# A change to a kernel

A Trainium2 kernel in raw Bass. Each change is traced through the code before it is run; then its result is given, and at the end why.

## The inputs

From the reference program:

~~~python
D_MODEL = 1024
BATCH = 1
SEQ = 512
DEPTH = 2
N_EVEN = (DEPTH + 1) // 2
N_ODD = DEPTH // 2
HGRN_HEADS = 4
HGRN_DK = 128
HGRN_DV = 128
HGRN_QK_WIDTH = HGRN_HEADS * HGRN_DK
HGRN_V_WIDTH = HGRN_HEADS * HGRN_DV
HGRN_CHUNK = 32
S5_WIDTH = D_MODEL // 2
S5_GROUP = 16
S5_GROUPS = S5_WIDTH // S5_GROUP
S5_STATE = 64
EVEN_PROJ = 2 * HGRN_QK_WIDTH + 2 * HGRN_V_WIDTH + S5_WIDTH
EVEN_MIX = HGRN_V_WIDTH + S5_WIDTH
GDN_HEADS = 8
GDN_DK = 128
GDN_DV = 128
GDN_QK = GDN_HEADS * GDN_DK
GDN_V = GDN_HEADS * GDN_DV
GDN_CONV = 4
GDN_CHUNK = 64
ODD_PROJ = 2 * GDN_QK + 2 * GDN_V + 2 * GDN_HEADS
PEER_HEADS = 8
PEER_NKEYS = 128
PEER_EXPERTS = PEER_NKEYS * PEER_NKEYS
PEER_DKEY = 256
PEER_DHALF = PEER_DKEY // 2
PEER_TOPK = 16
PEER_BLOCK = 128
RMS_EPS = 1e-6
L2_EPS = 1e-6
kernel_name = 'hybrid_hgrn2_s5_gdn_peer'
~~~

The reference program's inputs, by name, type and shape:

~~~text
x: float32 [1, 512, 1024]
norm_mix_w: float32 [2, 1024]
norm_ffn_w: float32 [2, 1024]
norm_out_w: float32 [1024]
ev_in_w: float32 [1, 1024, 2560]
ev_out_w: float32 [1, 1024, 1024]
hgrn_lb: float32 [2, 512]
hgrn_gn_w: float32 [1, 128]
s5_a_re: float32 [1, 32, 64]
s5_a_im: float32 [1, 32, 64]
s5_log_dt: float32 [1, 32]
s5_b_re: float32 [1, 32, 64, 16]
s5_b_im: float32 [1, 32, 64, 16]
s5_c_re: float32 [1, 32, 16, 64]
s5_c_im: float32 [1, 32, 16, 64]
s5_d: float32 [1, 32, 16]
s5_glu_w: float32 [1, 512, 512]
od_in_w: float32 [1, 1024, 4112]
od_out_w: float32 [1, 1024, 1024]
gdn_conv_w: float32 [1, 4, 3072]
gdn_a_log: float32 [1, 8]
gdn_dt_bias: float32 [1, 8]
gdn_gn_w: float32 [1, 128]
peer_wq: float32 [2, 1024, 2048]
peer_sub_keys: float32 [2, 2, 128, 128]
peer_u: float32 [2, 16384, 1024]
peer_v: float32 [2, 16384, 1024]
~~~

## The kernel

This version passes the check below. Parts that the changes do not touch are left out, as marked.

~~~python
import math
from contextlib import ExitStack
import concourse.bass as bass
from concourse import mybir
F32 = mybir.dt.float32
I32 = mybir.dt.int32
U32 = mybir.dt.uint32
ALU = mybir.AluOpType
ACT = mybir.ActivationFunctionType
AX = mybir.AxisListType
P = 128
D = 1024
T = 512
DC = D // P
TT = T // P
# ... lines 16 to 20 left out
PH = 8
NK = 128
TOPK = 16
E = NK * NK
EPS = 1e-6
HGRN_SCALE = 128 ** -0.5
GDN_SCALE = 128 ** -0.5
TWO_PI_HI = 6.28125
# ... lines 29 to 36 stand in the diff
ROUTE_SLOT = 11
NSLOT = 4
SMALL = [("norm_w", 5 * DC), ("s5_are", ST), ("s5_aim", ST), ("s5_ldt", ST), ("s5_d", 4),
# ... lines 40 to 47 left out
class Chain:
    def __init__(self, eng, sem):
        self.eng, self.sem, self.base, self.k = eng, sem, 0, 0
    def link(self, ins):
        self.k += 1
        ins.then_inc(self.sem, 1)
        self.eng.wait_ge(self.sem, self.base + self.k)
# ... lines 55 to 61 stand in the diff
    return head_in_at(1, hd) + 5 if g else (-139, -132, -112, -100)[hd]
def state_at(g, st):
# ... lines 64 to 86 left out
def front_step(p):
# ... lines 88 to 103 stand in the diff
    todo = []
# ... lines 105 to 121 left out
    todo.sort()
    return todo
WROUND = [int(x[0] // TOPK) for x in weight_order()]
# ... lines 125 to 138 stand in the diff
    return [x[1:] for x in todo]
SIDE = {x: n for n, x in enumerate(side_order())}
SIDE_MM = {}
_n = 0
for _x in SIDE:
# ... lines 144 to 147 left out
class Paced:
    def __init__(self, start, steps):
        self.start, self.steps, self.due = start, steps, start
    def upto(self, now):
# ... lines 152 to 158 stand in the diff
            return ctx.enter_context(nc.sbuf_tensor(name, shape, dt))
        def sem(name):
            return ctx.enter_context(nc.semaphore(name))
        h = sb("h", [P, DC, T])
        wring = sb("wring", [P, NSLOT, DC, P])
        scr = sb("scr", [P, 4, T])
        consts = sb("consts", [P, NSMALL])
        ident = sb("ident", [P, P])
        mean_d = sb("mean_d", [P, P])
        mean_h = sb("mean_h", [P, P])
        ones = sb("ones", [P, P])
        maskc = sb("maskc", [P, P])
        mask32 = sb("mask32", [P, P])
# ... lines 172 to 178 stand in the diff
        ps += [ctx.enter_context(nc.psum_tensor(f"ps{i}", [P, T], F32)) for i in range(4, 8)]
        def region(at, *shape):
            n = 1
            for x in shape:
                n *= x
            assert at + n <= ARENA, (at, n)
            v = arena[:, at:at + n]
            if len(shape) == 2:
                return v.rearrange("p (a b) -> p a b", a=shape[0])
            if len(shape) == 3:
                return v.rearrange("p (a b c) -> p a b c", a=shape[0], b=shape[1])
            return v
# ... lines 191 to 256 left out
            return arena[:, at:at + 258].rearrange("p (w t) -> p w t", w=2)
# ... lines 258 to 274 stand in the diff
        kbT, qdT, vb, invT, negA, inv, lmT, xs, kbe, ktail = (region(31256 + T * i, T) for i in range(10))
        zT = region(36376, GH, GT)
        gstate = region(38424, GH, P)
        maskl = region(39448, 2, 7, P)
        vnew = region(41240, 2, P)
        hsq = [[region(40200 + T * i, T) for i in range(4)], [region(26112 + T * i, T) for i in range(4)],
# ... lines 281 to 288 stand in the diff
        z_w = [region(28160 + D * c, DC, P) for c in range(DC)]
# ... lines 290 to 297 stand in the diff
        def raw_in(i):
# ... lines 299 to 303 left out
        def tl(j):
            return slice(P * j, P * j + P)
        def own_tokens(gi):
            return slice(GT * (gi % 2), GT * (gi % 2) + GT)
        def rcol(i, n, dt=F32):
            return cols[:, i:i + n].bitcast(dt) if dt is not F32 else cols[:, i:i + n]
# ... lines 310 to 313 left out
        sel_a, sel_b = rcol(192, TOPK, U32), rcol(208, TOPK, U32)
        pos_a, pos_b = rcol(224, TOPK), rcol(240, TOPK)
        exp_a, exp_b = rcol(256, TOPK), rcol(272, TOPK)
# ... lines 317 to 326 stand in the diff
            "z_done", "bc_mm", "kb_ready", "gq_exp", "qd_ready", "msk_mm", "lm_exp", "kk_mm", "negA_ready",
            "eye_ready", "ktr_mm", "kt_ready", "vtr_mm", "vb_ready", "qk_mm", "att_ready", "x_mm", "xs_copied",
# ... lines 329 to 337 stand in the diff
            "dve_own", "act_own", "pool_own", "s5_theta", "s5_trig_exp", "s5_ctab", "s5_bu", "s5_xy",
            "s5_pr", "s5_y", "ab_ready", "ab_tr", "baw_ready", "k0_mm", "k0_ready", "s5_ysum", "s5_gelu", "s5_glu", "s5_sig", "mixu_ready",
            "lb_ready", "hg_f", "hg_q", "hg_ln", "hg_cum", "hg_exp", "hg_qk", "hg_kd", "hg_v", "hg_g",
# ... lines 341 to 348 stand in the diff
            return tab_t[:, i, 0:ST * w].rearrange("p (a b) -> p a b", a=ST)
        @block.sync
        def _(sp):
            sp.dma_start(consts[:, :], small).then_inc(s["small_loaded"], 16)
            sp.dma_start(h[:, :, own_tokens(0)], xT[:, :, own_tokens(0)]).then_inc(x_loaded[0], 16)
            def load(n):
# ... lines 355 to 357 left out
                sp.dma_start(wring[:, n % NSLOT, :, :], wall[WEIGHTS[n][2]]).then_inc(w_arrived[n % NSLOT], 16)
            for n in range(NSLOT):
                load(n)
            sp.dma_start(bw, s5_b).then_inc(s["bc_loaded"], 16)
            sp.dma_start(bT, s5_bt).then_inc(s["bc_loaded"], 16)
            sp.dma_start(cw[:, 0:2], s5_c).then_inc(s["bc_loaded"], 16)
            sp.dma_start(h[:, :, own_tokens(1)], xT[:, :, own_tokens(1)]).then_inc(x_loaded[1], 16)
            sp.dma_start(glu_w2[0], glu_w).then_inc(s["glu_loaded"], 16)
            for c in range(4):
                sp.dma_start(first_w[c], wall[20 + c]).then_inc(s["first_w"], 16)
            for n in range(NSLOT, len(WEIGHTS)):
                if n == 14:
                    sp.wait_ge(s["k0_ready"], 1)
                    for c in range(4, DC):
                        sp.dma_start(first_w[c], wall[20 + c]).then_inc(s["first_w"], 16)
                if WROUND[n] < 0:
                    load(n)
            def store(t):
                sp.wait_ge(s["tile_normed"], t - 1)
                sp.dma_start(out[:, :, P * (t - TT):P * (t - TT) + P], ysq).then_inc(s["out_stored"], 16)
            def load_z(chunks):
                for c in chunks:
                    sp.dma_start(z_w[c], wall[68 + c]).then_inc(s["z_loaded"], 16)
            for r in range(ROUNDS + 1):
# ... lines 382 to 392 left out
                if r == 7:
                    sp.wait_ge(s["e_mm"], 40)
                    sp.dma_start(glu_w2[1], glu_w).then_inc(s["glu_loaded"], 16)
                for n in range(NSLOT, len(WEIGHTS)):
                    if WROUND[n] == r:
                        load(n)
                t = (r - 10) // PH
                if r >= 42 and (r - 10) % PH == 0:
                    store(t)
            store(2 * TT - 1)
            sp.wait_ge(s["out_stored"], 16 * TT)
        @block.gpsimd
        def _(pool):
# ... lines 406 to 417 left out
            row = scr[:, 0, 0:P].bitcast(I32)
            col = scr[:, 0, P:2 * P].bitcast(I32)
# ... lines 420 to 452 stand in the diff
                    pool.wait_ge(s["xn_ready"], 2)
# ... lines 454 to 463 stand in the diff
                for k in range(DC):
# ... lines 465 to 475 left out
            def weights(stream, count, half, o, rhs, first=True):
                n = WSLOT[stream, count]
                if half == 0:
                    pe.wait_ge(w_arrived[n % NSLOT], 16 * (n // NSLOT + 1))
                for k in range(4 * half, 4 * half + 4):
                    mm = pe.matmul(o, wring[:, n % NSLOT, k, :], rhs[k], start=(first and k == 0),
                                   stop=(k == DC - 1), skip_group_check=True)
                if half:
                    mm.then_inc(s[stream], 1)
            side = ps[7]
            def side_free(key):
                if SIDE[key]:
                    pe.wait_ge(s["side_done"], SIDE[key])
            def query(gi, q, c):
                if c == 0:
                    side_free(("q", gi, q))
                    pe.wait_ge(s["xn_ready"], gi + 1)
# ... lines 493 to 495 left out
            def scores(gi, q):
# ... lines 497 to 500 left out
                mm.then_inc(s["side_mm"], 1)
            def to_rows(t, i):
                side_free(("x", t, i))
                if t == 0:
# ... lines 505 to 537 stand in the diff
            def finish(t, i):
                side_free(("hy", t, i))
                if i == 0:
                    pe.wait_ge(s["y_copied"], t + 1)
                if i < 2:
                    for k in range(4 * i, 4 * i + 4):
                        pe.matmul(side[:, tl(k % 4)], ycur[:, tl(k)], ident[:, :], start=(k % 4 == 0), stop=False,
                                  skip_group_check=True)
                        mm = pe.matmul(side[:, tl(k % 4)], ident[:, :], h[:, k, tl(t % TT)], start=False,
                                       stop=(k % 4 == 3), skip_group_check=True)
                else:
                    for k in range(DC):
                        mm = pe.matmul(side[:, 0:P], mean_d[:, :], ysq[:, k, :], start=(k == 0), stop=(k == DC - 1))
                mm.then_inc(s["side_mm"], 1)
# ... lines 552 to 580 left out
            def states(g):
# ... lines 582 to 611 left out
                def read_out(last):
# ... lines 613 to 615 left out
                    if group[0] % 4 == 0:
# ... lines 617 to 619 left out
                        pe.matmul(ps[3][:, 0:P], k0[:, q, :], by_pairs(q)[:, 0, :], start=True, stop=False,
                                  skip_group_check=True)
# ... lines 622 to 657 left out
            def head(g, hd):
# ... lines 659 to 664 left out
                for t in range(2):
                    mm = pe.matmul(b0[:, tl(t)], head_ke(g, hd)[:, tl(t)], Q[:, tl(t)], start=(t == 0), stop=(t == 1),
                                   skip_group_check=True)
# ... lines 668 to 836 left out
            def back(m, p):
# ... lines 838 to 874 left out
                for l in range(7):
# ... lines 876 to 881 left out
                    for j in range(4):
                        mm = pe.matmul(ps[2][:, tl(j)], negA[:, tl(j)], inv[:, tl(j)], start=(j == 0), stop=(j == 3),
                                       skip_group_check=True)
# ... lines 885 to 910 left out
                for j in range(4):
                    mm = pe.matmul(ps[3][:, tl(j)], kbe[:, tl(j)], invT[:, tl(j)], start=(j == 0), stop=(j == 3),
                                   skip_group_check=True)
                mm.then_inc(s["kc_mm"], 1)
                pe.wait_ge(s["vb_ready"], n + 1)
                for t in range(2):
# ... lines 917 to 924 left out
                    for e in range(2):
                        j = 2 * e + t
                        mm = pe.matmul(ps[2][:, tl(e)], invT[:, tl(j)], vb[:, tl(j)], start=True, stop=not state,
                                       skip_group_check=True)
# ... lines 929 to 949 left out
                    if t == 0 or m == 0:
                        for e in range(2):
                            j = 2 * e + t
                            mm = pe.matmul(ps[2][:, tl(2 + e)], ktail[:, tl(j)], vnew[:, e, :], start=True, stop=True,
                                           skip_group_check=True)
# ... lines 955 to 981 left out
            paced = [Paced(proj_at(g, ("u", 0)), u_rows(g)) for g in range(2)]
# ... lines 983 to 1002 left out
            first_rows(1, 1, range(2))
# ... lines 1004 to 1030 stand in the diff
                    for c in range(2):
                        if now - 1.5 * c in queries:
# ... lines 1033 to 1045 stand in the diff
        def _(act):
            own = Chain(act, s["act_own"])
            def squares(g):
                act.wait_ge(x_loaded[g], 16)
# ... lines 1050 to 1074 left out
            side = ps[7]
            def mark(ins):
                own.k += 1
                ins.then_inc(own.sem, 1)
            def settled():
                act.wait_ge(own.sem, own.base + own.k)
            def query(gi, q):
                act.wait_ge(s["q_mm"], (PH * gi + q) * 2 + 2)
                act.activation(pq, side[:, :].rearrange("p (c t) -> p c t", c=2), ACT.Copy).then_inc(s["side_done"], 1)
            def scores(gi, q):
                act.wait_ge(s["side_mm"], SIDE_MM["sc", gi, q])
                if gi:
                    act.wait_ge(s["ids_ready"], 2 * PH * (gi - 1) + PH + q + 1)
                act.activation(sc.rearrange("p (t g) k -> p t g k", t=2)[:, :, q, :],
# ... lines 1089 to 1112 stand in the diff
                    act.wait_ge(s["out_stored"], 16 * (t - TT))
                for i in range(2):
                    m = act.activation(ycur[:, T * i:T * i + T], ps[4 + i][:, :], ACT.Copy)
                m.then_inc(s["y_copied"], 1)
            def finish(t, i):
                act.wait_ge(s["side_mm"], SIDE_MM["hy", t, i])
                if i < 2:
                    src = side[:, :].rearrange("p (k t) -> p k t", k=4)
                    act.activation(h[:, 4 * i:4 * i + 4, tl(t % TT)], src, ACT.Copy)
                    act.activation(ysq[:, 4 * i:4 * i + 4, :], src, ACT.Square).then_inc(s["side_done"], 1)
                else:
                    if t >= 2:
                        act.wait_ge(s["tile_normed"], (1, 1, 2, 2, 3, 4)[t - 2])
                    root = trt[:, tl(t % 2)]
                    act.activation(root, side[:, 0:P], ACT.Ln, bias=eps_col).then_inc(s["side_done"], 1)
                    act.wait_ge(s["side_done"], SIDE["hy", t, i] + 1)
                    act.activation(root, root, ACT.Exp, scale=-0.5).then_inc(s["tile_root"], 1)
            def decay_rate():
                act.activation(na, small_in("ab")[:, 0:GH], ACT.Exp).then_inc(s["s5_trig_exp"], 1)
            def u_rows(g):
                for i in range(4):
                    yield proj_at(g, ("u", i)) - proj_at(g, ("u", 0)) + 3
                    act.wait_ge(s["e_mm"], PROJ_N[g, ("u", i)] + 1)
                    act.activation(uT[:, i, :], u_bank(g, i), ACT.Copy).then_inc(s["u_ready"], 1)
            def pair_weights():
                for i in range(2):
                    act.wait_ge(s["ab_tr"], i + 1)
                    act.activation(baw[:, i], ps[(2, 7)[i]][:, :].rearrange("p (q t) -> p q t", q=4),
                                   ACT.Copy).then_inc(s["baw_ready"], 1)
                yield 0
            def head_in(g, hd):
                n = 4 * g + hd
                b0, b1 = head_banks(g, hd)
                lo = slice(0, GT)
# ... lines 1147 to 1165 left out
            def head(g, hd):
# ... lines 1167 to 1169 left out
                lo = slice(0, GT)
# ... lines 1171 to 1361 left out
            paced = [Paced(proj_at(g, ("u", 0)), u_rows(g)) for g in range(2)]
# ... lines 1363 to 1371 left out
            for x in range(-360, 0):
                for part in paced:
                    part.upto(x / 2)
# ... lines 1375 to 1382 stand in the diff
            first_scores(1)
# ... lines 1384 to 1396 stand in the diff
                        finish(done, (2.5, 3.5, 5).index(k))
                    if k == 7.5 and r + 1 < ROUNDS:
                        soft(r + 1)
                    now = TOPK * r + k
                    if now - 3.5 in queries:
# ... lines 1402 to 1411 stand in the diff
                        part.upto(TOPK * r + k)
            y_rows(2 * TT - 1)
            for i in range(3):
                finish(2 * TT - 1, i)
        @block.vector
        def _(dve):
            own = Chain(dve, s["dve_own"])
            link = own.link
            tt, ts = dve.tensor_tensor, dve.tensor_scalar
            stt = dve.scalar_tensor_tensor
# ... lines 1422 to 1424 left out
            row = scr[:, 0, 0:P].bitcast(U32)
# ... lines 1426 to 1456 left out
            link(ts(t0, t0, -ROUND, None, ALU.add))
            link(stt(t1, t0, -TWO_PI_HI, th, ALU.mult, ALU.add))
            link(stt(t1, t0, -TWO_PI_LO, t1, ALU.mult, ALU.add))
# ... lines 1460 to 1473 stand in the diff
            link(tt(lbv, le[:, 0], lbm, ALU.mult))
            link(ts(oml, lbv, -1.0, 1.0, ALU.mult, ALU.add))
            ts(noml, oml, -1.0, None, ALU.mult).then_inc(s["lb_ready"], 1)
# ... lines 1477 to 1686 left out
            def mark(ins):
                own.k += 1
                ins.then_inc(own.sem, 1)
            def settled():
                dve.wait_ge(own.sem, own.base + own.k)
            def route(g):
# ... lines 1693 to 1727 left out
                dve.max(sel_v[:, 8:16], cand).then_inc(s["soft_in"], 1)
                yield
                dve.wait_ge(s["soft_in"], g + 1)
# ... lines 1731 to 1752 left out
                settled()
                for at, _, dst, _ in both:
                    m = dve.tensor_reduce(dst, at, AX.X, ALU.add)
# ... lines 1756 to 1799 stand in the diff
                if t < TT:
                    m, n, root, src, dst = t // 2, 2, trt, h[:, :, own_tokens(t // 2)], hm
                    if m:
                        dve.wait_ge(s["z_mm"], 8)
                else:
                    n, root, src, dst = 4, trt[:, tl(t % 2)], h[:, :, tl(t % TT)], ysq
                for i in range(4):
                    m = norm_apply(n, root, src, dst, (2 * i, 2 * i + 1))
                    if i < 3:
                        yield 7 + i
                m.then_inc(s["tile_normed"], 1)
            def masks():
                at = [zT[:, i // 2, P * (i % 2):P * (i % 2) + P] for i in range(7)]
                row, col, xr, sh = (x.bitcast(U32) for x in at[0:4])
# ... lines 1814 to 1937 left out
            def out_rows(gi):
                z = out_step(gi)
                for i in range(4):
                    yield 2 * z * i + z + 2
                    dve.wait_ge(s["o_mm"], 8 * gi + 2 * i - 6)
                    x = h[:, 2 * i:2 * i + 2, own_tokens(gi)]
                    tt(x, x, heads2(ps[i % 2][:, :]), ALU.add).then_inc(s["out_added"], 1)
# ... lines 1945 to 1947 left out
                dve.wait_ge(s["side_done"], SIDE["x", 2 * gi - 1, 1] + 1)
# ... lines 1949 to 1952 left out
                mm.then_inc(s["xn_ready"], 1)
            paced = [Paced(state_at(g, 0), states(g)) for g in range(2)]
            paced += [Paced(head_at(g, hd), head(g, hd)) for g in range(2) for hd in range(HG)]
            paced += [Paced(mixed_at(g), glu(g)) for g in range(2)]
            paced += [Paced(15 * TOPK + 2, masks())]
            paced += [Paced(TOPK * (PH * t + 9), tile_done(t)) for t in (1, 3, 4, 5, 6)]
            paced += [Paced(first_at(m), gates_in(m)) for m in range(2)]
            paced += [Paced(z_at(m, 0), z_in(m)) for m in range(1)]
            paced += [Paced(back_at(m, p), back(m, p)) for m in range(2) for p in range(4)]
            paced += [Paced(front_at(m, p), front(m, p)) for m in range(2) for p in range(4)]
            paced += [Paced(out_at(gi), out_rows(gi)) for gi in range(1, 4)]
            for x in range(-360, 0):
                for part in paced:
                    part.upto(x / 2)
            first_added(0)
# ... lines 1968 to 2002 stand in the diff
                pass
def host_layout(i):
# ... lines 2005 to 2009 left out
    def rows(w, c):
# ... lines 2011 to 2014 left out
    wall = np.concatenate([chunks(w) for w in (ev, f["ev_out_w"][0], f["peer_wq"][0], od[:, 0:4096],
# ... lines 2016 to 2039 left out
    }
    small = np.concatenate([parts[n].reshape(P, w) for n, w in SMALL], axis=1)
# ... lines 2042 to 2048 stand in the diff
    import concourse.bacc as bacc
    from concourse.bass_utils import run_bass_kernel_spmd
# ... lines 2051 to 2059 left out
~~~

## The check

Each version is built for the chip and then run in the instruction-level simulator with its race detector on. The run must end, and the outputs must be finite and agree with the reference within bounds. A version can fail by a data race, a semaphore race, a deadlock, NaN or inf, wrong values, a read of memory that it has not written, or a refusal by the build. The simulator fills memory that was never written with NaN and refuses most reads of bytes that still belong to an earlier tile. The race detector takes semaphore waits and drains, with what follows from them, as order. Queue order serves between TensorE's matmuls and transposes, except in the row-tile case below; on another engine it does not order a compute instruction's write after an earlier compute instruction's read, whatever the distance. It also counts as data races, when nothing orders them, two engines on one PSUM bank and 32-partition quadrant, reads included; two matmuls from different row tiles of one tiling mode into one bank and quadrant; and two Pool instructions in which different Q7 cores both read or both write the same 16 partitions, the cores being counted from each operand's start partition. A wait on an engine's compute instruction covers its earlier compute instructions. Most reads of SBUF or PSUM bytes last written under another tensor's name are refused, padding included.

## Change 1, to the kernel above

~~~diff
--- before.py
+++ after.py
@@ -29,8 +29,9 @@
 TWO_PI_LO = 6.283185307179586 - 6.28125
 ROUND = 12582912.0
 LOWEST = -3.0e38
-NU = 6
-NV = 10
+NS = 8
+NS_LONG = 15
+PAIRS = 4
 HEADS = PH * TT
 GT = 2 * P
 ROUNDS = 2 * HEADS
@@ -55,7 +56,6 @@
 def query_at(gi, q):
     r = (-2, 10, 30, 46)[gi] + q
     return 16 * r + (5 if r % 8 == 1 and r > 8 else 2)
-ROWS_ROUND = {1: 6, 2: 15, 3: 22, 4: 31, 5: 38, 6: 47, 7: 54}
 def head_in_at(g, hd):
     return 13 + 25 * hd if g else (-167, -152, -119, -107)[hd]
 def head_at(g, hd):
@@ -88,16 +88,18 @@
     return 3 if p else 2.5
 def out_at(gi):
     return (0, 126, z_at(0, DC) + 2, back_at(1, 3) + 34)[gi]
-X_TURNS = [(11, 16, 1), (30, 32, 3), (46, 48, 5), (48, 56, 6), (56, 64, 7)]
-X_TURN = {r: n for n, (lo, hi, t) in enumerate(X_TURNS) for r in range(lo, hi)}
 LONG_FROM = 46 * TOPK
-def v_slot(at):
-    return at % NV if at < LONG_FROM else at % (2 * NV)
-V_BEFORE = {}
-_last = {}
+def slot_of(at):
+    return at % NS if at < LONG_FROM else (at - LONG_FROM) % NS_LONG
+SLOT_BEFORE, SLOT_USE = {}, {}
+_uses = {}
 for _i in range(ROUNDS * TOPK):
-    V_BEFORE[_i] = _last.get(v_slot(_i))
-    _last[v_slot(_i)] = _i
+    _held = _uses.setdefault(slot_of(_i), [])
+    SLOT_BEFORE[_i] = _held[-1] if _held else None
+    SLOT_USE[_i] = len(_held) + 1
+    _held.append(_i)
+def rows_at(t, i):
+    return TOPK * PH * t + (-1, -0.5, 0.5, 1)[i]
 def out_step(gi):
     return 1.5
 def weight_order():
@@ -125,14 +127,15 @@
 WEIGHTS = [x[2:] for x in weight_order()]
 WSLOT = {(x[0], x[1]): n for n, x in enumerate(WEIGHTS)}
 def side_order():
-    todo = [(-8, "q", 0, -1), (-7, "sc", 0, -1), (-6, "x", 0, 0), (-5, "x", 0, 1), (-4, "q", 0, 0), (-3, "sc", 0, 0),
+    todo = [(-8, "q", 0, -1), (-7, "sc", 0, -1), (-6, "x", 0, 0), (-5.5, "x", 0, 1), (-5, "x", 0, 2), (-4.5, "x", 0, 3),
+            (-4, "q", 0, 0), (-3, "sc", 0, 0),
             (-2, "q", 0, 1), (-1, "sc", 0, 1)]
     for gi in range(4):
         for q in range(PH):
             if gi or q > 1:
                 todo += [(query_at(gi, q) + 1.5, "q", gi, q), (query_at(gi, q) + 4.5, "sc", gi, q)]
     for t in range(1, 2 * TT):
-        todo += [(TOPK * ROWS_ROUND[t] + 10.5 + i, "x", t, i) for i in range(2)]
+        todo += [(rows_at(t, i), "x", t, i) for i in range(4)]
     for t in range(2 * TT):
         todo += [(TOPK * (PH * t + 9) + (2, 3, 4.5)[i], "hy", t, i) for i in range(3)]
     todo.sort()
@@ -152,7 +155,7 @@
         while self.due <= now:
             step = next(self.steps, None)
             self.due = math.inf if step is None else self.start + step
-def trunk(nc, xT, wall, glu_w, s5_b, s5_bt, s5_c, small, u_tab, v_tab, out):
+def trunk(nc, xT, wall, glu_w, s5_b, s5_bt, s5_c, small, uv_tab, out):
     ctx = ExitStack()
     with ctx:
         def sb(name, shape, dt=F32):
@@ -172,7 +175,7 @@
         iota16 = sb("iota16", [P, TOPK])
         cols = sb("cols", [P, 640])
         rt = sb("rt", [P, T])
-        sel = sb("sel", [P, 152])
+        sel = sb("sel", [P, 192])
         arena = sb("arena", [P, ARENA])
         xps = [ctx.enter_context(nc.psum_tensor(f"xps{i}", [P, 2, T], F32)) for i in range(2)]
         ps = [xps[i // 2][:, i % 2, :] for i in range(4)]
@@ -258,17 +261,20 @@
         def by_pairs(q):
             return uT[:, q, :].rearrange("p (t e) -> p e t", e=2)
         sc = region(0, 2 * PH, 2 * NK)
-        xtok = region(4096, 2, D)
+        xrep = region(4096, 2, D)
         ycur = region(6144, D)
         ysq = ycur.rearrange("p (k t) -> p k t", k=DC)
         xn = region(7168, DC, GT)
         pq = region(9216, 2, GT)
-        uring = region(9728, NU, D)
-        vring = region(15872, NV, D)
-        vring_more = region(28160, NV, D)
-        def v_rows(at):
-            n = v_slot(at)
-            return vring[:, n, :] if n < NV else vring_more[:, n - NV, :]
+        ring = region(9728, NS, 2 * D)
+        ring_more = region(28160, NS_LONG - NS, 2 * D)
+        def pair_row(at, part):
+            n = slot_of(at)
+            row = ring[:, n, :] if n < NS else ring_more[:, n - NS, :]
+            return row[:, D * part:D * part + D]
+        def whole_row(at):
+            n = slot_of(at)
+            return ring[:, n, :] if n < NS else ring_more[:, n - NS, :]
         hm = region(26112, DC, GT)
         raw = [region(28160 + 520 * i, 520) for i in range(3)]
         conv = [region(29720 + T * i, T) for i in range(3)]
@@ -281,8 +287,7 @@
                [kbT, qdT, vb, negA]]
         mix = [[mixh[:, j, :] for j in range(HG)] + [uT[:, j, :] for j in range(4)], [zT[:, k, :] for k in range(DC)]]
         lowm = mask32
-        wdiag = scr[:, 0, :].rearrange("p (n c) -> p n c", c=32)
-        spw, spi = scr[:, 1, 0:P], scr[:, 1, P:2 * P]
+        wdiag = scr[:, 0, :].rearrange("p (b j c) -> p b j c", b=PAIRS, j=2)
         cand = scr[:, 1, GT:T]
         hot2 = scr[:, 2, 0:GT].rearrange("p (a b) -> p a b", a=TOPK)
         hot = scr[:, 2, GT:T].rearrange("p (a b) -> p a b", a=TOPK)
@@ -290,8 +295,7 @@
         z_gate = [region(41496 + T * i, T) for i in range(2)]
         tails = scr[:, 3, 0:72].rearrange("p (i a b) -> p i a b", i=3, b=3)
         trt, nrt = rt[:, 0:GT], rt[:, GT:T]
-        m8, bsel = sel[:, 0:8], sel[:, 8:24]
-        place = sel[:, 24:152].rearrange("p (s c) -> p s c", s=4)
+        swap, place = sel[:, 0:P], sel[:, P:P + 64]
         na = cols[:, 16:24]
         dec_c, beta_c, kbe_c, tail_c, tot_c, g_c, gt0, gt1 = (
             cols[:, 480 + 16 * i:496 + 16 * i].rearrange("p (t h) -> p t h", t=2) for i in range(8))
@@ -317,10 +321,13 @@
         soft_e, soft_m, soft_s = rcol(288, TOPK), rcol(304, 1), rcol(305, 1)
         ids = [rcol(320 + 16 * i, TOPK, U32) for i in range(2)]
         gate = [rcol(352 + 16 * i, TOPK) for i in range(2)]
+        gate_hi = rcol(448, 8)
         dots = [rcol(384 + 16 * i, TOPK) for i in range(2)]
         gelu = [rcol(416 + 16 * i, TOPK) for i in range(2)]
-        wgt = rcol(448, TOPK)
-        vids = [rcol(i, TOPK, U32) for i in (464, 608, 624)]
+        def own_half(x, hf):
+            return x[64 * hf:64 * hf + 64, :].rearrange("p (e j) -> p e j", j=2)[:, :, hf]
+        def other_half(x, hf):
+            return x[64 * hf:64 * hf + 64, :].rearrange("p (e j) -> p e j", j=2)[:, :, 1 - hf]
         s = {n: sem(n) for n in (
             "z_loaded", "z_mm", "ba_mm", "beta_ready", "a_abs", "a_ln", "gcol_ready", "dec_mm", "cols_exp",
             "scale_cols", "tail_exp", "raw_ready", "conv_done", "l2_sq", "l2_sum", "l2_root", "l2_done", "v_ready",
@@ -329,9 +336,9 @@
             "y_mm", "wt_done", "wt_act", "kc_mm", "kc_ready", "vn_mm", "vn_ready", "gds_mm", "gs_ready", "go_done",
             "g_sq", "g_sum", "g_root", "mix1_ready", "out_added", "hsq_ready", "hsum", "h_root", "xn_ready",
             "first_w", "first_mm", "xn_first", "q_first",
-            "q_mm", "m_mm", "o_mm", "side_mm", "side_done", "x_copied", "na_ready",
-            "ids_spread", "ids_mm", "vids_ready", "w_spread", "w_mm",
-            "soft_in", "soft_exp", "ids_ready", "u_free", "v_free", "gelu_ready", "w_ready",
+            "q_mm", "m_mm", "o_mm", "side_mm", "side_done", "na_ready",
+            "ids_found", "ids_mm", "gate_found", "gate_mm",
+            "soft_in", "soft_exp", "ids_ready", "dot_done", "v_free", "gelu_ready", "w_ready",
             "y_copied", "tile_root",
             "tile_normed", "small_loaded", "bc_loaded", "glu_loaded", "out_stored",
             "const_pool", "masks_built", "sq_ready", "sum_ready", "root_ready", "hm_ready", "e_mm", "u_ready",
@@ -341,8 +348,7 @@
             "hg_att", "hg_attm", "hg_tr", "hg_trc", "hg_ds", "hg_st", "hg_o", "hg_sq", "hg_sum",
             "hg_root", "mixh_ready")}
         x_loaded = [sem(f"x_loaded{g}") for g in range(2)]
-        u_arrived = [sem(f"u_arrived{i}") for i in range(NU)]
-        v_arrived = [sem(f"v_arrived{i}") for i in range(NV)]
+        arrived = [sem(f"arrived{i}") for i in range(NS_LONG)]
         w_arrived = [sem(f"w_arrived{i}") for i in range(NSLOT)]
         block = ctx.enter_context(nc.Block())
         def s5t(i, w):
@@ -420,33 +426,21 @@
             pool.iota(row, [[0, P]], base=0, channel_multiplier=1)
             pool.iota(col, [[1, P]], base=0, channel_multiplier=0).then_inc(s["const_pool"], 1)
             pool.memset(lanes0, 0.0).then_inc(s["const_pool"], 1)
-            def gather_u(g, k):
+            def gather(g, k):
                 at = g * TOPK + k
                 if k == 0:
                     pool.wait_ge(s["ids_ready"], g + 1)
                     if g == 0:
                         pool.wait_ge(s["first_mm"], 4)
-                if at >= NU:
-                    pool.wait_ge(s["u_free"], at - NU + 1)
-                pool.indirect_dma_start(
-                    out=uring[:, at % NU, :], out_offset=None, in_=u_tab,
-                    in_offset=bass.IndirectOffsetOnAxis(ap=ids[g % 2][:, k:k + 1], axis=0)
-                ).then_inc(u_arrived[at % NU], 16)
-            def gather_v(g, k):
-                at = g * TOPK + k
-                if k == 0:
-                    pool.wait_ge(s["vids_ready"], g + 1)
                 if at == LONG_FROM:
                     pool.wait_ge(s["xn_ready"], 4)
-                if at >= LONG_FROM:
-                    pool.wait_ge(v_arrived[at % NV], 16 * (at // NV))
-                if V_BEFORE[at] is not None:
-                    pool.wait_ge(s["v_free"], V_BEFORE[at] + 1)
+                if SLOT_BEFORE[at] is not None:
+                    pool.wait_ge(s["v_free"], SLOT_BEFORE[at] // 2 * 2 + 2)
                 pool.indirect_dma_start(
-                    out=v_rows(at), out_offset=None, in_=v_tab,
-                    in_offset=bass.IndirectOffsetOnAxis(ap=vids[g % 3][:, k:k + 1], axis=0)
-                ).then_inc(v_arrived[at % NV], 16)
-            for r in range(ROUNDS + 1):
+                    out=whole_row(at), out_offset=None, in_=uv_tab,
+                    in_offset=bass.IndirectOffsetOnAxis(ap=ids[g % 2][:, k:k + 1], axis=0)
+                ).then_inc(arrived[slot_of(at)], 16)
+            for r in range(ROUNDS):
                 if r == 15:
                     row = zT[:, 0, 0:P].bitcast(I32)
                     col = zT[:, 0, P:2 * P].bitcast(I32)
@@ -454,10 +448,7 @@
                     pool.iota(row, [[0, P]], base=0, channel_multiplier=1)
                     pool.iota(col, [[1, P]], base=0, channel_multiplier=0).then_inc(s["const_pool"], 1)
                 for k in range(TOPK):
-                    if r < ROUNDS:
-                        gather_u(r, k)
-                    if r:
-                        gather_v(r - 1, k)
+                    gather(r, k)
         @block.tensor
         def _(pe):
             def norm_sum(g):
@@ -505,33 +496,33 @@
                     pe.wait_ge(s["xn_first"], 1)
                 else:
                     pe.wait_ge(s["xn_ready"], t // 2 + 1)
+                at = P * (t % 2) + 64 * (i // 2)
                 for k in range(4):
-                    mm = pe.transpose(side[:, tl(k)], xn[:, 4 * i + k, tl(t % 2)], ident[:, :])
+                    for e in range(2):
+                        mm = pe.matmul(side[64 * e:64 * e + 64, tl(k)], xn[:, 4 * (i % 2) + k, at:at + 64], ident[:, :],
+                                       start=True, stop=True, skip_group_check=True)
                 mm.then_inc(s["side_mm"], 1)
-            def spread_ids(g):
-                pe.wait_ge(s["ids_spread"], g + 1)
-                if g == 1:
-                    pe.wait_ge(s["vids_ready"], 1)
-                elif g:
-                    pe.wait_ge(s["w_ready"], g - 1)
-                pe.matmul(ps[6][:, 0:TOPK], spi, bsel, start=True, stop=True).then_inc(s["ids_mm"], 1)
-            def spread_w(g):
-                pe.wait_ge(s["w_spread"], g + 1)
-                pe.wait_ge(s["vids_ready"], min(g + 2, ROUNDS))
-                pe.matmul(ps[6][:, 0:TOPK], spw, bsel, start=True, stop=True).then_inc(s["w_mm"], 1)
+            def swap_ids(g):
+                pe.wait_ge(s["ids_found"], g + 1)
+                if g:
+                    pe.wait_ge(s["ids_ready"], g)
+                pe.matmul(ps[6][:, 0:8], swap, exp_a[:, 8:16], start=True, stop=True,
+                          skip_group_check=True).then_inc(s["ids_mm"], 1)
+            def swap_gates(g):
+                pe.wait_ge(s["gate_found"], 2 * g + 1)
+                if g:
+                    pe.wait_ge(s["gate_found"], 2 * g)
+                pe.matmul(ps[6][:, 8:16], swap, gate_hi, start=True, stop=True,
+                          skip_group_check=True).then_inc(s["gate_mm"], 1)
             def values(g, b):
-                if b == 0:
-                    pe.wait_ge(s["w_ready"], g + 1)
-                    if g and g % PH == 0:
-                        pe.wait_ge(s["y_copied"], g // PH)
+                at = g * TOPK + 2 * b
+                pe.wait_ge(s["w_ready"], 8 * g + b + 1)
+                if b == 0 and g and g % PH == 0:
+                    pe.wait_ge(s["y_copied"], g // PH)
                 for half in range(2):
-                    for j in range(4):
-                        n = 4 * b + j
-                        at = g * TOPK + n
-                        if half == 0:
-                            pe.wait_ge(v_arrived[at % NV], (at // NV + 1) * 16)
-                        mm = pe.matmul(ps[4 + half][32 * j:32 * j + 32, :], wdiag[:, n, :],
-                                       v_rows(at)[:, T * half:T * half + T],
+                    for j in range(2):
+                        mm = pe.matmul(ps[4 + half][64 * j:64 * j + 64, :], wdiag[:, b % PAIRS, j, :],
+                                       pair_row(at + j, 1)[:, T * half:T * half + T],
                                        start=(g % PH == 0 and b == 0), stop=False, skip_group_check=True)
                         if half:
                             mm.then_inc(s["v_free"], 1)
@@ -1004,27 +995,26 @@
             first_query(0)
             first_scores(0)
             first_rows(1, 1, range(2, DC))
-            to_rows(0, 0)
-            to_rows(0, 1)
+            swap_ids(0)
+            for i in range(4):
+                to_rows(0, i)
             first_sum(1)
+            swap_gates(0)
             first_query(1)
             first_scores(1)
             query(0, 1, 0)
             query(0, 1, 1)
-            spread_ids(0)
             scores(0, 1)
             queries = {query_at(gi, q): (gi, q) for gi in range(4) for q in range(PH) if gi or q > 1}
-            rows = {ROWS_ROUND[t]: t for t in ROWS_ROUND}
+            rows = {rows_at(t, i): (t, i) for t in range(1, 2 * TT) for i in range(4)}
             for r in range(ROUNDS + 1):
                 done = r // PH - 1 if r % PH == 1 and r > PH else None
                 for x in range(2 * TOPK):
                     k = x / 2
-                    if k == 0 and r >= 2:
-                        values(r - 2, 3)
-                    if k == 2 and r:
-                        spread_w(r - 1)
-                    if k in (4, 8, 12) and r:
-                        values(r - 1, int(k) // 4 - 1)
+                    if k == 1 and r:
+                        values(r - 1, 7)
+                    if r < ROUNDS and k > 1 and k % 2 == 1:
+                        values(r, int(k) // 2 - 1)
                     if k in (2, 3, 4.5) and done is not None:
                         finish(done, (2, 3, 4.5).index(k))
                     now = TOPK * r + k
@@ -1033,13 +1023,14 @@
                             query(*queries[now - 1.5 * c], c)
                     if now - 4.5 in queries:
                         scores(*queries[now - 4.5])
-                    if k in (10.5, 11.5) and r in rows:
-                        to_rows(rows[r], int(k > 11))
-                    if k == (13 if r == 0 else 10.5) and r + 1 < ROUNDS:
-                        spread_ids(r + 1)
+                    if now in rows:
+                        to_rows(*rows[now])
+                    if k == 8.5 and r + 1 < ROUNDS:
+                        swap_ids(r + 1)
+                    if k == 12.5 and r + 1 < ROUNDS:
+                        swap_gates(r + 1)
                     for part in paced:
                         part.upto(TOPK * r + k)
-            values(ROUNDS - 1, 3)
             for i in range(3):
                 finish(2 * TT - 1, i)
         @block.scalar
@@ -1089,24 +1080,17 @@
                                side[:, :].rearrange("p (t k) -> p t k", t=2), ACT.Copy).then_inc(s["side_done"], 1)
             def to_rows(t, i):
                 act.wait_ge(s["side_mm"], SIDE_MM["x", t, i])
-                if t >= 2:
-                    act.wait_ge(s["u_free"], PH * TOPK * (t - 1))
-                act.activation(xtok[:, t % 2, T * i:T * i + T], side[:, :], ACT.Copy).then_inc(s["side_done"], 1)
-            def rows_to_psum(n):
-                lo, hi, t = X_TURNS[n]
-                act.wait_ge(s["side_done"], SIDE["x", t, 1] + 1)
-                act.wait_ge(s["xn_ready"], min(t // 2 + 2, 4))
-                if n >= 4:
-                    act.wait_ge(s["u_free"], TOPK * X_TURNS[n - 2][1])
-                for i in range(2):
-                    m = act.activation(xps[n % 2][:, i, :], xtok[:, t % 2, T * i:T * i + T], ACT.Copy)
-                m.then_inc(s["x_copied"], 1)
+                if t:
+                    act.wait_ge(s["dot_done"], PH * TOPK * t - 1 + i // 2)
+                act.activation(xrep[:, i // 2, T * (i % 2):T * (i % 2) + T], side[:, :],
+                               ACT.Copy).then_inc(s["side_done"], 1)
             def soft(g):
                 act.wait_ge(s["soft_in"], g + 1)
                 act.activation(soft_e, sel_v, ACT.Exp, bias=soft_m, accum_out=soft_s).then_inc(s["soft_exp"], 1)
-            def gelus(g):
-                act.wait_ge(s["u_free"], (g + 1) * TOPK)
-                act.activation(gelu[g % 2], dots[g % 2], ACT.Gelu).then_inc(s["gelu_ready"], 1)
+            def gelus(g, b):
+                act.wait_ge(s["dot_done"], g * TOPK + 2 * b + 2)
+                act.activation(gelu[g % 2][:, 2 * b:2 * b + 2], dots[g % 2][:, 2 * b:2 * b + 2],
+                               ACT.Gelu).then_inc(s["gelu_ready"], 1)
             def y_rows(t):
                 act.wait_ge(s["v_free"], (t + 1) * PH * TOPK)
                 if t > TT:
@@ -1375,8 +1359,8 @@
             first_norm(0)
             first_query(0)
             first_scores(0)
-            to_rows(0, 0)
-            to_rows(0, 1)
+            for i in range(4):
+                to_rows(0, i)
             soft(0)
             first_norm(1)
             first_query(1)
@@ -1384,13 +1368,15 @@
             query(0, 1)
             scores(0, 1)
             queries = {query_at(gi, q): (gi, q) for gi in range(4) for q in range(PH) if gi or q > 1}
-            rows = {ROWS_ROUND[t]: t for t in ROWS_ROUND}
+            rows = {rows_at(t, i): (t, i) for t in range(1, 2 * TT) for i in range(4)}
             for r in range(ROUNDS + 1):
                 done = r // PH - 1 if r % PH == 1 and r > PH else None
                 for x in range(2 * TOPK):
                     k = x / 2
                     if k == 0 and r:
-                        gelus(r - 1)
+                        gelus(r - 1, 7)
+                    if r < ROUNDS and k >= 2 and k % 2 == 0:
+                        gelus(r, int(k) // 2 - 1)
                     if k == 1 and done is not None:
                         y_rows(done)
                     if k in (2.5, 3.5, 5) and done is not None:
@@ -1402,10 +1388,8 @@
                         query(*queries[now - 3.5])
                     if now - 5 in queries:
                         scores(*queries[now - 5])
-                    if k in (11, 12) and r in rows:
-                        to_rows(rows[r], int(k > 11))
-                    if k == 13.5 and r + 1 in X_TURN and r + 1 == X_TURNS[X_TURN[r + 1]][0]:
-                        rows_to_psum(X_TURN[r + 1])
+                    if now - 0.5 in rows:
+                        to_rows(*rows[now - 0.5])
                     if r == 15 and k == 2:
                         decay_rate()
                     for part in paced:
@@ -1460,14 +1444,9 @@
             link(ts(t1, t1, -3.1415925, 3.1415925, ALU.max, ALU.min))
             ts(sn_h, t1, 0.5, None, ALU.mult)
             dve.tensor_copy(sn, t1).then_inc(s["s5_theta"], 1)
-            fold = region(22528, 8)
-            dve.memset(place, 0.0)
-            dve.tensor_reduce(m8, ident[:, :].rearrange("p (b i) -> p i b", i=8), AX.X, ALU.add)
-            dve.tensor_reduce(bsel.rearrange("p (s j) -> p j s", s=4),
-                              ident[:, :].rearrange("p (j s i) -> p j s i", j=4, s=4), AX.X, ALU.add)
-            link(dve.tensor_reduce(fold, ident[:, :].rearrange("p (i k) -> p i k", i=8), AX.X, ALU.add))
-            for sub in range(4):
-                m = dve.tensor_copy(place[:, sub, 8 * sub:8 * sub + 8], fold)
+            dve.tensor_copy(swap[:, 0:64], ident[:, 64:P])
+            dve.tensor_copy(swap[:, 64:P], ident[:, 0:64])
+            link(tt(place, ident[:, 0:64], ident[:, 64:P], ALU.add))
             dve.wait_ge(s["s5_trig_exp"], 3)
             link(tt(lbm, le[:, 0], le[:, 1], ALU.add))
             link(dve.reciprocal(lbm, lbm))
@@ -1756,44 +1735,50 @@
                 mark(m)
                 yield
                 settled()
-                mark(stt(exp_a, exp_a, float(NK), exp_b, ALU.mult, ALU.add))
+                stt(exp_a, exp_a, float(NK), exp_b, ALU.mult, ALU.add).then_inc(s["ids_found"], 1)
                 yield
-                settled()
-                ts(ids[g % 2], exp_a, float(g // HEADS * E), None, ALU.add).then_inc(s["ids_ready"], 1)
-                tt(spi.rearrange("p (i k) -> p i k", i=8), exp_a.unsqueeze(1).to_broadcast([P, 8, TOPK]),
-                   m8.unsqueeze(2).to_broadcast([P, 8, TOPK]), ALU.mult).then_inc(s["ids_spread"], 1)
+                dve.wait_ge(s["ids_found"], g + 1)
+                for hf in range(2):
+                    ts(own_half(ids[g % 2], hf), exp_a[64 * hf:64 * hf + 64, 0:8], float(g // HEADS * E), None, ALU.add)
             def gates(g):
                 dve.wait_ge(s["soft_exp"], g + 1)
                 mark(dve.reciprocal(soft_s, soft_s))
                 settled()
-                mark(ts(gate[g % 2], soft_e, soft_s, None, ALU.mult))
-            def value_ids(g):
+                if g:
+                    dve.wait_ge(s["gate_mm"], g)
+                for hf in range(2):
+                    r = slice(64 * hf, 64 * hf + 64)
+                    ts(own_half(gate[g % 2], hf), soft_e[r, 0:8], soft_s[r, :], None, ALU.mult)
+                ts(gate_hi, soft_e[:, 8:16], soft_s, None, ALU.mult).then_inc(s["gate_found"], 1)
+            def gates_across(g):
+                dve.wait_ge(s["gate_mm"], g + 1)
+                for hf in range(2):
+                    m = dve.tensor_copy(other_half(gate[g % 2], hf), ps[6][64 * hf:64 * hf + 64, 8:16])
+                m.then_inc(s["gate_found"], 1)
+            def ids_across(g):
                 dve.wait_ge(s["ids_mm"], g + 1)
-                ts(vids[g % 3], ps[6][:, 0:TOPK], float(g // HEADS * E), None, ALU.add).then_inc(s["vids_ready"], 1)
+                for hf in range(2):
+                    m = ts(other_half(ids[g % 2], hf), ps[6][64 * hf:64 * hf + 64, 0:8], float(g // HEADS * E), None,
+                           ALU.add)
+                m.then_inc(s["ids_ready"], 1)
             def dot(g, k):
                 at = g * TOPK + k
-                if g % PH == 0 and k == 0:
-                    dve.wait_ge(s["side_done"], SIDE["x", g // PH, 1] + 1)
-                dve.wait_ge(u_arrived[at % NU], (at // NU + 1) * 16)
-                x = xtok[:, g // PH % 2, :]
-                if g in X_TURN:
-                    x = xps[X_TURN[g] % 2][:, :, :].rearrange("p a b -> p (a b)")
-                    if k == 0:
-                        dve.wait_ge(s["x_copied"], X_TURN[g] + 1)
-                dve.tensor_tensor_reduce(uring[:, at % NU, :], uring[:, at % NU, :], x, 1.0, 0.0,
-                                         ALU.mult, ALU.add, dots[g % 2][:, k:k + 1]).then_inc(s["u_free"], 1)
-            def weights(g):
-                dve.wait_ge(s["gelu_ready"], g + 1)
-                mark(tt(wgt, gelu[g % 2], gate[g % 2], ALU.mult))
-            def spread(g):
-                settled()
-                tt(spw.rearrange("p (i k) -> p i k", i=8), wgt.unsqueeze(1).to_broadcast([P, 8, TOPK]),
-                   m8.unsqueeze(2).to_broadcast([P, 8, TOPK]), ALU.mult).then_inc(s["w_spread"], 1)
-            def diagonals(g):
-                dve.wait_ge(s["w_mm"], g + 1)
-                tt(wdiag.rearrange("p (s j) c -> p s j c", s=4),
-                   ps[6][:, 0:TOPK].rearrange("p (s j) -> p s j", s=4).unsqueeze(3).to_broadcast([P, 4, 4, 32]),
-                   place.unsqueeze(2).to_broadcast([P, 4, 4, 32]), ALU.mult).then_inc(s["w_ready"], 1)
+                if g % PH == 0 and k < 2:
+                    dve.wait_ge(s["side_done"], SIDE["x", g // PH, 2 * k + 1] + 1)
+                dve.wait_ge(arrived[slot_of(at)], 16 * SLOT_USE[at])
+                u = pair_row(at, 0)
+                dve.tensor_tensor_reduce(u, u, xrep[:, k % 2, :], 1.0, 0.0, ALU.mult, ALU.add,
+                                         dots[g % 2][:, k:k + 1]).then_inc(s["dot_done"], 1)
+            def weights(g, b):
+                dve.wait_ge(s["gelu_ready"], 8 * g + b + 1)
+                if b == 0:
+                    dve.wait_ge(s["gate_found"], 2 * g + 2)
+                if 8 * g + b >= PAIRS:
+                    dve.wait_ge(s["v_free"], 2 * (8 * g + b - PAIRS) + 2)
+                for n in (2 * b, 2 * b + 1):
+                    m = stt(wdiag[:, b % PAIRS, n % 2, :], place, gelu[g % 2][:, n:n + 1],
+                            gate[g % 2][:, n:n + 1].to_broadcast([P, 64]), ALU.mult, ALU.mult)
+                m.then_inc(s["w_ready"], 1)
             def tile_done(t):
                 yield 6
                 dve.wait_ge(s["tile_root"], t + 1)
@@ -1968,35 +1953,36 @@
             first_apply(0)
             for _ in route(0):
                 pass
+            ids_across(0)
             first_added(1)
+            gates(0)
             first_apply(1)
+            gates_across(0)
             nxt = route(1)
             for r in range(ROUNDS + 1):
                 for k in range(TOPK):
                     if r < ROUNDS:
                         dot(r, k)
-                    if r == 0 and k == 0:
-                        gates(0)
-                        value_ids(0)
-                    if r and k == 1:
-                        weights(r - 1)
-                    if r and k == 1:
-                        spread(r - 1)
-                    if r and k == 3:
-                        diagonals(r - 1)
+                    if r and k == 0:
+                        weights(r - 1, 7)
+                    if r < ROUNDS and k >= 2 and k % 2 == 0:
+                        weights(r, k // 2 - 1)
                     for part in paced:
                         part.upto(TOPK * r + k)
-                    if k == ROUTE_SLOT:
+                    if k == 8:
                         for _ in nxt:
                             pass
+                    if k == ROUTE_SLOT:
                         nxt = route(r + 2) if r + 2 < ROUNDS else iter(())
                     next(nxt, None)
                     if k % 2 == 0:
                         next(nxt, None)
+                    if r + 1 < ROUNDS and k == 9:
+                        ids_across(r + 1)
                     if r + 1 < ROUNDS and k == 10:
                         gates(r + 1)
                     if r + 1 < ROUNDS and k == 14:
-                        value_ids(r + 1)
+                        gates_across(r + 1)
                     for part in paced:
                         part.upto(TOPK * r + k + 0.5)
             for _ in tile_done(2 * TT - 1):
@@ -2042,7 +2028,7 @@
     return {
         "xT": rows(f["x"][0].T, DC), "wall": wall, "glu_w": rows(f["s5_glu_w"][0], 4),
         "s5_b": b.reshape(P, 2, 4, P), "s5_bt": b.reshape(P, 2, 4, P).transpose(3, 1, 2, 0), "s5_c": c.reshape(P, 2, ST, 32), "small": small,
-        "u_tab": f["peer_u"].reshape(2 * E, D), "v_tab": f["peer_v"].reshape(2 * E, D),
+        "uv_tab": np.concatenate([f["peer_u"].reshape(2 * E, D), f["peer_v"].reshape(2 * E, D)], axis=1),
     }
 def kernel(**inputs):
     import numpy as np
~~~

### Trace

1. Hunks in order.
 - Constants: `NS = 8`, `NS_LONG = 15`, `PAIRS = 4` replace NU and NV. `slot_of`, `SLOT_BEFORE`, `SLOT_USE` and `rows_at` replace the V tables, `ROWS_ROUND` and `X_TURNS`.
 - `side_order`: four "x" entries per tile instead of two.
 - `trunk` takes one table `uv_tab`; `sel` grows to 192 columns.
 - Arena: `xrep` replaces `xtok`. `ring` (8 x 2048) and `ring_more` (7 x 2048) replace the u and v rings. `wdiag` becomes [P, 4, 2, 64]. `swap`, `gate_hi` and the half views are new, and `place` is redefined.
 - Semaphores: `ids_found`, `gate_found`, `gate_mm`, `dot_done`, `arrived[15]`.
 - Pool: one `gather` per slot.
 - PE: `to_rows` in four parts; `swap_ids` and `swap_gates` into `ps[6]`; `values` per pair into `ps[4]` and `ps[5]`, now called in the same round except for the last pair.
 - ACT: `to_rows`, `gelus(g, b)`; the PSUM copies of x are gone.
 - DVE: setup of `swap` and `place`, route tail, `gates`, `ids_across`, `gates_across`, `dot`, `weights`, main loop.
 - Host: `uv_tab` is the two tables side by side.

2. Space and slots. `ring` covers 9728 to 26112, the span the two old rings had. `ring_more` covers 28160 to 42496; `z_gate` already reaches 41496 + 1024 = 42520, so ARENA admits it. Its first use is index 744, behind `pool.wait_ge(s["xn_ready"], 4)` at index 736. 736 % 8 = 0 and (736 - 736) % 15 = 0, so slot 0 follows slot 7 (735). Slot 8 first appears at 744 with no holder before. `16 * SLOT_USE[at]` counts per slot, and each reuse waits on `v_free`, so no two gathers in flight share a semaphore.

3. Is the earlier overwriting of 15872 to 26112 ordered after the startup data? `ids_ready` 1 now comes from `ids_across(0)`, after `ids_mm` 1, which PE issues after `first_rows(1, 1, range(2, DC))`. Those matmuls are complete by then. What else lives there is in left-out lines.

4. Are the halves mapped correctly? `swap[k, m]` is 1 for k = m + 64 or m = k + 64. Partition p, slot n of parity j holds token 64j + p % 64: ranks 0..7 when p is in half j, ranks 8..15 through `swap` otherwise. `xrep[:, j]` repeats tokens 64j.. in both halves. `place[p, c]` is 1 for p % 64 = c, and the output goes to partitions 64j.., so each token sums its 16 experts. Values agree.

5. Can `swap_gates(g)` write bank 6 while DVE reads ids there? It waits `gate_found` 2g+1, raised in `gates(g)` after `ids_across(g)` on DVE; a wait on an engine's compute instruction covers its earlier compute instructions. `swap_ids(g)` waits `ids_found` g+1. For g = r + 2 that comes at the end of a route started at k = 11 of round r, while `gates_across(r + 1)` sits at k = 14. Six steps run by then; the full yield count is in left-out lines.

6. PSUM accumulation: `start` is true for b = 0 of g % 8 = 0, once per half and per j. The Trainium skill's PSUM page says a first matmul clears only its bank on the quadrants written; j = 0 and j = 1 own different quadrants. Nothing is erased.

7. `xrep` reuse: part i waits `dot_done >= 128t - 1 + i // 2`. The last even dot of tile t-1 is index 128t - 2 (count 128t - 1), the last odd one 128t - 1 (count 128t). Both covered. `dot(g, 0)` waits for part 1 and `dot(g, 1)` for part 3. DVE issues `weights(r-1, 7)` between them, which PE needs at k = 1 before `to_rows(t, 3)`. This chain moves.

8. Startup: PE `swap_ids(0)` stands before `to_rows(0, i)`, and ACT `soft(0)` after `to_rows(0, i)`. `ids_found` 1 comes from `route(0)`, whose visible waits do not include `soft_exp`; only `gates(0)` waits for that. No cycle. In round 0, gathers 0..7 need no slot. Gather 8 waits `v_free` 2, from `values(0, 0)` at PE k = 3, which needs `w_ready` 1 from DVE `weights(0, 0)` at k = 2, which needs `gelus(0, 0)` and dots 0 and 1. It moves.

9. Round 8, the first tile change. PE at r = 8, k = 3 issues `values(8, 0)`. Since b = 0 and g % PH = 0, it executes `pe.wait_ge(s["y_copied"], g // PH)`, that is y_copied >= 1. Who raises it? Only `y_rows(t)` on ACT, once per call. In the ACT loop it is called by `if k == 1 and done is not None`, with `done = r // PH - 1 if r % PH == 1 and r > PH`. So `y_rows(0)` is issued at r = 9, k = 1; the other call follows the loop.

10. Can ACT reach r = 9, k = 1 while PE stands still? Before it come `gelus(8, 0)` to `gelus(8, 6)` at k = 2..14 of round 8 and `gelus(8, 7)` at r = 9, k = 0. The last waits `dot_done >= 8*16 + 14 + 2 = 144`, and `gelus(8, 4)` waits 138.

11. Can DVE deliver those dots? Dot (8, 8) is index 136, slot 0. Its gather waits `v_free >= SLOT_BEFORE // 2 * 2 + 2`; SLOT_BEFORE[136] = 128, so 130. Through `values(7, 7)` v_free stands at 128; 129 and 130 come from `values(8, 0)`, which is blocked. The gather is never issued, `arrived[0]` does not reach its count, and DVE stops at dot (8, 8) with dot_done = 136. ACT then stops at `gelus(8, 4)` (138) at the latest. A second closure exists: `weights(8, 4)` waits `v_free >= 2 * (68 - 4) + 2 = 130` too.

12. Does any other route raise y_copied or free a slot? `v_free` is raised only in `values`, and PE is in order at the blocked wait. In the old schedule `values(8, 0)` was issued at r = 9, k = 4, after the ACT place k = 1, and the dots of round 8 released the u ring through `u_free` alone. Now u and v share a slot and the values run one round earlier, while `y_rows` kept its place. The cycle is PE (y_copied) -> ACT (dot_done) -> DVE (arrived) -> Pool (v_free) -> PE.

13. Same-engine reuse: `gates(r + 1)` rewrites `gate` last read by `weights(r-1, 7)`. Its `mark(...)` and `settled()` wait on a later DVE instruction, which covers that read. `gate_hi` waits `gate_mm`, `wdiag` waits `v_free`, and `gelu` is rewritten after a `dot_done` later than its reader. No race is visible in rounds 0 to 7.

14. Ranking: the cycle of steps 9 to 12 holds on every schedule, since every count in it is fixed by printed lines. The doubts in steps 3 and 5 hang on unseen lines. The forecast is a deadlock in round 8, the first round of the second token tile.

Verdict before the run: it deadlocks (chance of passing: 3 in 100).

### Result

The version deadlocked.

~~~text
DeadlockException: Deadlock detected!
simulate(): machine quiescent with 36 timeline(s) still parked — deadlock:
  core 0 I-1005: parked on SemWait { wait: SyncWait { sync_type: semaphore, id: 173, ant_name: Some("v_free"), wait_mode: sem_ge_imm, wait_value: Some(130), wait_reg: None }, receive_overhead_ns: 8 }
  core 0 I-12857: parked on SemWait { wait: SyncWait { sync_type: semaphore, id: 150, ant_name: Some("out_added"), wait_mode: sem_ge_imm, wait_value: Some(7), wait_reg: None }, receive_overhead_ns: 8 }
  core 0 I-17417: parked on SemWait { wait: SyncWait { sync_type: semaphore, id: 161, ant_name: Some("o_mm"), wait_mode: sem_ge_imm, wait_value: Some(6), wait_reg: None }, receive_overhead_ns: 7 }
[cut]
~~~

## Trying a fix

Steps 9 to 12 found this fault. The parked wait for `v_free` at 130 is the one counted in step 11 for the gather of index 136. `values(8, 0)` must raise it but needs `y_copied` 1, so `y_rows(0)` must come one round earlier on ACT.

~~~diff
--- before.py
+++ after.py
@@ -1378,6 +1378,6 @@
                     if r < ROUNDS and k >= 2 and k % 2 == 0:
                         gelus(r, int(k) // 2 - 1)
-                    if k == 1 and done is not None:
-                        y_rows(done)
+                    if k == 1 and r and r % PH == 0 and r < ROUNDS:
+                        y_rows(r // PH - 1)
                     if k in (2.5, 3.5, 5) and done is not None:
                         finish(done, (2.5, 3.5, 5).index(k))
~~~

At r = 8, k = 1, `y_rows(0)` needs `v_free` 128 from `values(7, 7)`, which needs only `gelus(7, 7)` and `weights(7, 7)`, both issued at k = 0. It then frees `values(8, 0)`. `r < ROUNDS` leaves tile 7 to the call after the loop. New risks are a left-out reader of the `ycur` span in round 8 and later faults the deadlock hid, such as the lifetime of `ring_more` or `xn`. They leave moderate doubt. Chance of passing: 70 in 100.

The patched version passed the check.

The pass confirms that the deadlock is gone; nothing ran on a chip. The patch cures it, and `values(8, 0)` keeps its new round. "needs only" is false: `weights(7, 7)` also follows `dot(8, 0)`, which waits for row part 1, `SIDE["x", g // PH, 2 * k + 1] + 1`. The doubts over `ycur` and `ring_more` rested on left-out lines. The wait for `SIDE["x", 2 * gi - 1, 1] + 1` before `xn_ready` still names part 1, though part 3 is now last. It is no fault that the check found: for `gi` = 1 the wait for `o_mm` 6 in `out_rows` is on a PE instruction issued after part 3, and so covers it. For the later tiles the deciding lines are left out.

## Why change 1 failed

The deciding rule comes from the code: an engine stands at a semaphore wait until it is met, and `y_copied` is raised only by `y_rows`. Before the change `y_rows(0)` at round 9, k = 1 preceded `values(8, 0)` at k = 4, and the u ring was freed by the dots alone.

A chip would hang as well: the Trainium skill's page on debugging hangs names an unsatisfiable set of semaphore waits as a cause.

The trace in hindsight. The forecast of the trace was right. Step 9 decided it, with step 10 showing that ACT cannot reach round 9.

Step 11 is likely wrong on where DVE stops. `out_rows(1)`, i = 2, waits `o_mm` >= 8 + 4 - 6 = 6 and is due at 126 + 9.5 = 135.5, after dot (8, 7) and before dot (8, 8). The message's wait for `o_mm` 6 fits that, and `dot_done` is 136 either way. DVE then likely waits on PE directly, and the link DVE (arrived) -> Pool in step 12 is a second closure. The link ACT (`dot_done`) in that step is likely not the one at which ACT stood either. The same step of `out_rows(1)` raises `out_added`, and the message's wait for `out_added` 7 is likely ACT's, met before `gelus(8, 4)`; the line that makes this wait is left out.

Steps 3 and 5 rested on left-out lines. The patched version leaves that code as it was and passed, so the checker found no fault there.

To carry over. When work is moved a round earlier on one engine, recheck every wait inside it against the place where the producing engine raises that semaphore, and ask whether that engine can get there while the first stands still.
